# Stick-breaking attention moved to a query-on-partition layout, with a reversed vector scan in place of the triangular matmuls

A Trainium2 kernel in Tile, reviewed for correctness before it was run.

## The reference

~~~python
import math
import jax
import jax.numpy as jnp
from jax import lax
import numpy as np
D_MODEL = 2048
BATCH = 1
SEQ = 256
DEPTH = 1
DIFF_WIDTH = D_MODEL // 2
SB_WIDTH = D_MODEL - DIFF_WIDTH
DIFF_QK_DIM = 64
DIFF_V_DIM = 2 * DIFF_QK_DIM
DIFF_HEADS = DIFF_WIDTH // DIFF_V_DIM
SB_HEAD_DIM = 128
SB_HEADS = SB_WIDTH // SB_HEAD_DIM
D_FF = 4 * D_MODEL
ROPE_THETA = 500000.0
ROPE_FRACTION_DEN = 4
BLOCK_Q = 128
NORM_EPS = 1e-6
NEG_INF = -1e30
PROJ_SPLITS = (
    2 * DIFF_HEADS * DIFF_QK_DIM,
    2 * DIFF_HEADS * DIFF_QK_DIM,
    DIFF_HEADS * DIFF_V_DIM,
    SB_HEADS * SB_HEAD_DIM,
    SB_HEADS * SB_HEAD_DIM,
    SB_HEADS * SB_HEAD_DIM,
)
PROJ_WIDTH = sum(PROJ_SPLITS)
kernel_name = "hymba_diff_stickbreaking_hybrid"
def rmsnorm(x, g):
    xf = x.astype(jnp.float32)
    y = xf * lax.rsqrt(jnp.mean(jnp.square(xf), axis=-1, keepdims=True) + NORM_EPS)
    return (y * g.astype(jnp.float32)).astype(x.dtype)
def partial_rotary(x, pos):
    d = x.shape[-1]
    rot = d // ROPE_FRACTION_DEN
    half = rot // 2
    inv_freq = ROPE_THETA ** (-jnp.arange(0, rot, 2, dtype=jnp.float32) / rot)
    ang = pos.astype(jnp.float32)[:, None] * inv_freq[None, :]
    cos = jnp.cos(ang)[None, :, None, :]
    sin = jnp.sin(ang)[None, :, None, :]
    xr = x[..., :rot].astype(jnp.float32)
    x1, x2 = xr[..., :half], xr[..., half:]
    rotated = jnp.concatenate([x1 * cos - x2 * sin, x2 * cos + x1 * sin], axis=-1)
    return jnp.concatenate([rotated.astype(x.dtype), x[..., rot:]], axis=-1)
def to_blocks(a):
    b, s = a.shape[0], a.shape[1]
    return jnp.swapaxes(a.reshape(b, s // BLOCK_Q, BLOCK_Q, *a.shape[2:]), 0, 1)
def from_blocks(a):
    a = jnp.swapaxes(a, 0, 1)
    return a.reshape(a.shape[0], a.shape[1] * a.shape[2], *a.shape[3:])
def differential_attention(q1, q2, k1, k2, v, lam):
    s_len = q1.shape[1]
    key_pos = jnp.arange(s_len)
    scale = DIFF_QK_DIM ** -0.5
    def block(args):
        qb1, qb2, qpos = args
        causal = key_pos[None, :] <= qpos[:, None]
        def probs(qb, k):
            sc = jnp.einsum("bqhd,bkhd->bhqk", qb, k,
                            preferred_element_type=jnp.float32) * scale
            return jax.nn.softmax(jnp.where(causal, sc, NEG_INF), axis=-1)
        w = probs(qb1, k1) - lam * probs(qb2, k2)
        return jnp.einsum("bhqk,bkhd->bqhd", w.astype(v.dtype), v)
    qpos = jnp.arange(s_len).reshape(-1, BLOCK_Q)
    out = lax.map(block, (to_blocks(q1), to_blocks(q2), qpos))
    return from_blocks(out)
def stick_breaking_attention(q, k, v):
    s_len = q.shape[1]
    key_pos = jnp.arange(s_len)
    scale = SB_HEAD_DIM ** -0.5
    def block(args):
        qb, qpos = args
        strict = key_pos[None, :] < qpos[:, None]
        z = jnp.einsum("bqhd,bkhd->bhqk", qb, k,
                       preferred_element_type=jnp.float32) * scale
        log_beta = jax.nn.log_sigmoid(z)
        log_one_minus = jnp.where(strict, jax.nn.log_sigmoid(-z), 0.0)
        log_stick = lax.cumsum(log_one_minus, axis=3, reverse=True) - log_one_minus
        a = jnp.where(strict, jnp.exp(log_beta + log_stick), 0.0)
        return jnp.einsum("bhqk,bkhd->bqhd", a.astype(v.dtype), v)
    qpos = jnp.arange(s_len).reshape(-1, BLOCK_Q)
    out = lax.map(block, (to_blocks(q), qpos))
    return from_blocks(out)
def setup_inputs(seed: int = 0) -> dict:
    key = jax.random.key(seed)
    ks = jax.random.split(key, 16)
    f32 = jnp.float32
    def normal(k, shape, scale):
        return jax.random.normal(k, shape, f32) * scale
    return {
        "x": normal(ks[0], (BATCH, SEQ, D_MODEL), 1.0),
        "ln1": 1.0 + normal(ks[1], (DEPTH, D_MODEL), 0.02),
        "w_in": normal(ks[2], (DEPTH, D_MODEL, PROJ_WIDTH), D_MODEL ** -0.5),
        "lambda_q1": normal(ks[3], (DEPTH, DIFF_QK_DIM), 0.1),
        "lambda_k1": normal(ks[4], (DEPTH, DIFF_QK_DIM), 0.1),
        "lambda_q2": normal(ks[5], (DEPTH, DIFF_QK_DIM), 0.1),
        "lambda_k2": normal(ks[6], (DEPTH, DIFF_QK_DIM), 0.1),
        "diff_head_norm": 1.0 + normal(ks[7], (DEPTH, DIFF_V_DIM), 0.02),
        "sb_head_norm": 1.0 + normal(ks[8], (DEPTH, SB_HEAD_DIM), 0.02),
        "w_out": normal(ks[9], (DEPTH, DIFF_WIDTH + SB_WIDTH, D_MODEL), (DIFF_WIDTH + SB_WIDTH) ** -0.5),
        "ln2": 1.0 + normal(ks[10], (DEPTH, D_MODEL), 0.02),
        "w_mlp_in": normal(ks[11], (DEPTH, D_MODEL, D_FF), D_MODEL ** -0.5),
        "w_mlp_out": normal(ks[12], (DEPTH, D_FF, D_MODEL), 0.2 * D_FF ** -0.5),
        "ln_f": 1.0 + normal(ks[13], (D_MODEL,), 0.02),
    }
def reference(x, ln1, w_in, lambda_q1, lambda_k1, lambda_q2, lambda_k2,
              diff_head_norm, sb_head_norm, w_out, ln2, w_mlp_in, w_mlp_out, ln_f):
    b, s_len, _ = x.shape
    pos = jnp.arange(s_len)
    split_points = list(np.cumsum(PROJ_SPLITS)[:-1])
    for l in range(DEPTH):
        lam_init = 0.8 - 0.6 * math.exp(-0.3 * l)
        h = rmsnorm(x, ln1[l])
        proj = h @ w_in[l]
        dq, dk, dv, sq, sk, sv = jnp.split(proj, split_points, axis=-1)
        dq = dq.reshape(b, s_len, DIFF_HEADS, 2, DIFF_QK_DIM)
        dk = dk.reshape(b, s_len, DIFF_HEADS, 2, DIFF_QK_DIM)
        q1 = partial_rotary(dq[..., 0, :], pos)
        q2 = partial_rotary(dq[..., 1, :], pos)
        k1 = partial_rotary(dk[..., 0, :], pos)
        k2 = partial_rotary(dk[..., 1, :], pos)
        dv = dv.reshape(b, s_len, DIFF_HEADS, DIFF_V_DIM)
        lam = (jnp.exp(jnp.sum(lambda_q1[l].astype(jnp.float32) * lambda_k1[l].astype(jnp.float32)))
               - jnp.exp(jnp.sum(lambda_q2[l].astype(jnp.float32) * lambda_k2[l].astype(jnp.float32)))
               + lam_init)
        diff_out = differential_attention(q1, q2, k1, k2, dv, lam)
        diff_out = rmsnorm(diff_out, diff_head_norm[l]) * (1.0 - lam_init)
        sq = sq.reshape(b, s_len, SB_HEADS, SB_HEAD_DIM)
        sk = sk.reshape(b, s_len, SB_HEADS, SB_HEAD_DIM)
        sv = sv.reshape(b, s_len, SB_HEADS, SB_HEAD_DIM)
        sb_out = rmsnorm(stick_breaking_attention(sq, sk, sv), sb_head_norm[l])
        mixed = jnp.concatenate([diff_out.reshape(b, s_len, DIFF_WIDTH),
                                 sb_out.reshape(b, s_len, SB_WIDTH)], axis=-1)
        x = x + mixed @ w_out[l]
        h = rmsnorm(x, ln2[l])
        x = x + jnp.square(jax.nn.relu(h @ w_mlp_in[l])) @ w_mlp_out[l]
    return rmsnorm(x, ln_f)
_first_inputs = setup_inputs
def setup_inputs(seed=0):
    import zlib
    import numpy as np
    out = dict(_first_inputs(seed))
    spreads = {}
    factors = {'ln1': 2.785,
     'lambda_q1': 4.798,
     'lambda_k1': 3.482,
     'lambda_q2': 8.0,
     'diff_head_norm': 6.236,
     'sb_head_norm': 5.155,
     'ln2': 8.0,
     'ln_f': 2.775}
    for name, (base, spread) in spreads.items():
        noise = np.random.default_rng([zlib.crc32(name.encode()), seed]).standard_normal(out[name].shape)
        drawn = base * np.exp(spread * noise) if base else spread * noise
        out[name] = jnp.asarray(drawn.astype(out[name].dtype))
    for name, factor in factors.items():
        out[name] = (out[name] * factor).astype(out[name].dtype)
    return out
_narrow_inputs = setup_inputs
def setup_inputs(seed=0):
    out = dict(_narrow_inputs(seed))
    wider = {'lambda_q2': 12.0, 'diff_head_norm': 3.85, 'sb_head_norm': 3.8, 'ln_f': 3.12}
    for name, times in wider.items():
        mean = out[name].mean()
        out[name] = (mean + times * (out[name] - mean)).astype(out[name].dtype)
    return out
_drawn_inputs = setup_inputs
def setup_inputs(seed=0):
    import zlib
    import numpy as np
    out = dict(_drawn_inputs(seed))
    spreads = {}
    factors = {'lambda_q2': 6.33}
    for name, (base, spread) in spreads.items():
        noise = np.random.default_rng([zlib.crc32(name.encode()), seed]).standard_normal(out[name].shape)
        drawn = base * np.exp(spread * noise) if base else spread * noise
        out[name] = jnp.asarray(drawn.astype(out[name].dtype))
    for name, factor in factors.items():
        out[name] = (out[name] * factor).astype(out[name].dtype)
    return out
~~~

## The kernel before

This version passed the check below.

~~~python
import math
from collections import deque
from contextlib import ExitStack
import concourse.bass as bass
import concourse.tile as tile
from concourse import mybir
from concourse.masks import make_identity
from concourse._compat import with_exitstack
F32 = mybir.dt.float32
F32R = mybir.dt.float32r
BF16 = mybir.dt.bfloat16
AF = mybir.ActivationFunctionType
ALU = mybir.AluOpType
AX = mybir.AxisListType
PSUM = bass.MemoryType.PSUM
P = 128
S = 256
D = 2048
DFF = 4 * D
NT = S // P
KT = D // P
NB = 512
CK = 4
HK = 2
HG = 4
EPS = 1e-6
TINY = 1e-36
NEG = -1e30
BIG = 2.0 ** 95
FMAX = 3.4028235e38
LN_IN = 2.0 ** -32
LN_OUT = -16.0 * math.log(2.0)
LAM_INIT = 0.8 - 0.6 * math.exp(-0.3 * 0)
W_BUFS = 3
S_BUFS = 4
START_ORDER = "x0 c0 x1 c1 m0 x2 c2 m1 c3 x3 m2 x4 c4 m3 c5 x5 m4 x6 c6 m5 c7 x7 m6"
WARM0, WARM1 = 5, 4
AHEAD = 3
@with_exitstack
def tile_hybrid_layer(
    ctx: ExitStack,
    tc: tile.TileContext,
    x: bass.AP,
    ln1: bass.AP,
    w_in: bass.AP,
    lambda_q1: bass.AP,
    lambda_k1: bass.AP,
    lambda_q2: bass.AP,
    lambda_k2: bass.AP,
    diff_head_norm: bass.AP,
    sb_head_norm: bass.AP,
    w_out: bass.AP,
    ln2: bass.AP,
    w_mlp_in: bass.AP,
    w_mlp_out: bass.AP,
    ln_f: bass.AP,
    rope: bass.AP,
    out: bass.AP,
):
    nc = tc.nc
    nc.scalar.preload_act_table_set("natural_log_exp_and_others")
    cpool = ctx.enter_context(tc.tile_pool(name="cpool", bufs=1))
    wpool = ctx.enter_context(tc.tile_pool(name="wpool", bufs=W_BUFS))
    spool = ctx.enter_context(tc.tile_pool(name="spool", bufs=S_BUFS))
    apool = ctx.enter_context(tc.tile_pool(name="apool", bufs=16))
    tiny = ctx.enter_context(tc.tile_pool(name="tiny", bufs=4))
    x_v = x[0].rearrange("(t p) c -> p t c", p=P)
    xt = [cpool.tile([P, NT, NB], F32, tag=f"x{nb}", name=f"x{nb}") for nb in range(4)]
    rows1 = cpool.tile([KT, P], F32, name="rows1")
    rows2 = cpool.tile([KT + 2, P], F32, name="rows2")
    lamv = cpool.tile([P, 4, 64], F32, name="lamv")
    rope_t = cpool.tile([P, NT, 2, 16], F32, name="rope_t")
    def small_loads():
        nc.sync.dma_start(rows2[0:KT, :], ln2[0].rearrange("(k p) -> k p", p=P))
        nc.sync.dma_start(rows2[KT:KT + 1, :], diff_head_norm)
        nc.sync.dma_start(rows2[KT + 1:KT + 2, :], sb_head_norm)
        nc.sync.dma_start(rope_t, rope)
        for i, l in enumerate((lambda_q1, lambda_k1, lambda_q2, lambda_k2)):
            nc.sync.dma_start(lamv[:, i, :], l[0].partition_broadcast(P))
    idle = cpool.tile([P, NB], BF16, name="idle")
    nc.vector.memset(idle, 0.0)
    ident = cpool.tile([P, P], F32, name="ident")
    make_identity(nc, ident)
    one_c = cpool.tile([P, 1], F32, name="one_c")
    nc.vector.memset(one_c, 1.0)
    eps_c = cpool.tile([P, 1], F32, name="eps_c")
    nc.vector.memset(eps_c, EPS * LN_IN)
    lnout_c = cpool.tile([P, 1], F32, name="lnout_c")
    nc.vector.memset(lnout_c, LN_OUT)
    three_c = cpool.tile([P, 1], F32, name="three_c")
    nc.vector.memset(three_c, 3.0)
    identb = cpool.tile([P, P], BF16, name="identb")
    nc.gpsimd.tensor_copy(identb, ident)
    negtri = cpool.tile([P, P], F32, name="negtri")
    nc.gpsimd.memset(negtri, -1.0)
    nc.gpsimd.affine_select(out=negtri, in_=negtri, compare_op=ALU.is_ge, fill=0.0,
                            base=0, pattern=[[-1, P]], channel_multiplier=1)
    negone = cpool.tile([P, P], F32, name="negone")
    nc.gpsimd.memset(negone, -1.0)
    dmask = cpool.tile([P, 2 * P], F32, name="dmask")
    smask = cpool.tile([P, 2 * P], BF16, name="smask")
    nc.gpsimd.memset(dmask, 0.0)
    nc.gpsimd.memset(smask, 0.0)
    for seg in (0, 1):
        sl = dmask[:, seg * P:(seg + 1) * P]
        nc.gpsimd.affine_select(out=sl, in_=sl, compare_op=ALU.is_ge, fill=NEG,
                                base=0, pattern=[[-1, P]], channel_multiplier=1)
        sl = smask[:, seg * P:(seg + 1) * P]
        nc.gpsimd.affine_select(out=sl, in_=sl, compare_op=ALU.is_ge, fill=NEG,
                                base=-1, pattern=[[1, P]], channel_multiplier=-1)
    negtri_r = cpool.tile([P, P], F32R, name="negtri_r")
    nc.vector.tensor_copy(negtri_r, negtri)
    def rsqrt_mean(ss, n, width, name, r, eps=EPS, most=FMAX):
        v = tiny.tile([P, n], F32, tag=f"v{n}", name=f"v_{name}")
        nc.vector.tensor_scalar(v, ss, 1.0 / width, eps, op0=ALU.mult, op1=ALU.add)
        nc.vector.tensor_scalar(v, v, TINY, BIG, op0=ALU.max, op1=ALU.min)
        lv = tiny.tile([P, n], F32, tag=f"lv{n}", name=f"lv_{name}")
        nc.scalar.activation(lv, v, AF.Ln, scale=LN_IN)
        r0 = tiny.tile([P, n], F32, tag=f"r0{n}", name=f"r0_{name}")
        nc.scalar.activation(r0, lv, AF.Exp, scale=-0.5, bias=lnout_c)
        a = tiny.tile([P, n], F32, tag=f"a{n}", name=f"a_{name}")
        nc.vector.scalar_tensor_tensor(a, v, -0.5, r0, op0=ALU.mult, op1=ALU.mult)
        nc.vector.tensor_tensor(a, a, r0, op=ALU.mult)
        nc.vector.scalar_tensor_tensor(a, a, 1.5, r0, op0=ALU.add, op1=ALU.mult)
        nc.vector.scalar_tensor_tensor(r, ss, most, a, op0=ALU.is_le, op1=ALU.mult)
    def split_pair(dst, ps, g, per_kt):
        if per_kt:
            for j in range(HK):
                nc.scalar.activation(dst[:, j, 0, :], ps[:, j * S:(j + 1) * S], AF.Copy, scale=g[:, j:j + 1])
            for j in range(HK):
                nc.vector.scalar_tensor_tensor(dst[:, j, 1, :], ps[:, j * S:(j + 1) * S], g[:, j:j + 1],
                                               dst[:, j, 0, :].bitcast(F32),
                                               op0=ALU.mult, op1=ALU.subtract)
        else:
            pv = ps.rearrange("p (k s) -> p k s", k=HK)
            nc.scalar.activation(dst[:, :, 0, :], pv, AF.Copy, scale=g)
            nc.vector.scalar_tensor_tensor(dst[:, :, 1, :], pv, g,
                                           dst[:, :, 0, :].bitcast(F32),
                                           op0=ALU.mult, op1=ALU.subtract)
    jobs = []
    chunks = []
    def add_chunk(view, products, after=None, pools=None):
        c = len(chunks)
        chunks.append(view)
        nh = CK // HK
        for h in range(nh):
            jobs.append((c, h, products, after if h == nh - 1 else None, pools))
    wt = {}
    sp = {}
    mlp = {"n": 0}
    state = {"dma": 0, "conv": 0, "job": 0, "ahead": AHEAD}
    def issue_dma():
        c = state["dma"]
        if c < len(chunks):
            pool = mlp["w"] if "w" in mlp and c % 2 else wpool
            t = pool.tile([P, CK, NB], F32, tag="w", name=f"w{c}")
            if c == 0:
                for h in range(2):
                    cs = slice(h * S, (h + 1) * S)
                    nc.sync.dma_start(xt[0][:, :, cs], x_v[:, :, cs])
                    if h == 0:
                        nc.sync.dma_start(rows1, ln1[0].rearrange("(k p) -> k p", p=P))
                    nc.sync.dma_start(t[:, h * HK:(h + 1) * HK, :], chunks[0][:, h * HK:(h + 1) * HK, :])
            else:
                if c < len(xt):
                    nc.sync.dma_start(xt[c], x_v[:, :, c * NB:(c + 1) * NB])
                step = HK if c == 1 else CK
                for k in range(0, CK, step):
                    ks = slice(k, k + step)
                    nc.sync.dma_start(t[:, ks, :], chunks[c][:, ks, :])
            if c == 3:
                small_loads()
            wt[c] = t
            state["dma"] += 1
    def issue_conv():
        i = state["conv"]
        if i >= len(jobs):
            return
        c, h, _, _, pools = jobs[i]
        state["conv"] += 1
        if c is None:
            return
        w = wt[c][:, h * HK:(h + 1) * HK, :]
        pool = mlp["split"] if "split" in mlp and i % 3 == 2 else spool
        ph, pl = pools or ((pool, "wh"), (pool, "wl"))
        wh = ph[0].tile([P, HK, NB], F32R, tag=ph[1], name=f"wh{i}")
        for j in (range(HK) if i == 0 else (slice(0, HK),)):
            state["wh"] = nc.scalar.copy(wh[:, j], w[:, j])
        wl = pl[0].tile([P, HK, NB], F32R, tag=pl[1], name=f"wl{i}")
        for j in (range(HK) if i == 0 else (slice(0, HK),)):
            state["wl"] = nc.vector.tensor_tensor(wl[:, j], w[:, j], wh[:, j].bitcast(F32), op=ALU.subtract)
        sp[i] = (wh, wl)
        if h == CK // HK - 1:
            del wt[c]
            issue_dma()
    side = deque()
    hooks = {}
    def tick(n=2):
        for task in list(side)[:n]:
            try:
                next(task)
            except StopIteration:
                side.remove(task)
    def run_jobs(upto, nside=3):
        while state["job"] < upto:
            i = state["job"]
            if i in hooks:
                hooks[i]()
            while state["conv"] < min(i + 1 + state["ahead"], len(jobs)):
                issue_conv()
            c, h, products, after, _ = jobs[i]
            products(h, *sp.pop(i, (None, None)))
            if after is not None:
                after()
            tick(nside)
            if n_proj <= i < n_out0:
                tick(nside)
            state["job"] += 1
    def products_acc(get_acc, act, k0, first, last):
        def f(h, wh, wl):
            acc = get_acc()
            for j in range(HK):
                kt = k0 + h * HK + j
                a = act(kt)
                for t in range(NT):
                    st = slice(t * P, (t + 1) * P)
                    s0 = first and h == 0 and j == 0
                    s1 = last and h == CK // HK - 1 and j == HK - 1
                    nc.tensor.matmul(acc[t], a[:, 0, st], wh[:, j, :], start=s0, stop=False)
                    nc.tensor.matmul(acc[t], a[:, 0, st], wl[:, j, :], start=False, stop=False)
                    state["mm"] = nc.tensor.matmul(acc[t], a[:, 1, st], wh[:, j, :], start=False, stop=s1)
        return f
    xs = [None] * (KT // HK)
    mixT = [None] * (KT // HK)
    def act_xs(kt):
        return xs[kt // HK][:, kt % HK]
    def act_mix(kt):
        while mixT[kt // HK] is None:
            tick()
        return mixT[kt // HK][:, kt % HK]
    ps_acc = ctx.enter_context(tc.tile_pool(name="ps_acc", bufs=4, space=PSUM))
    ps_tp = ctx.enter_context(tc.tile_pool(name="ps_tp", bufs=1, space=PSUM))
    attn = ExitStack()
    ap_ = attn.enter_context(tc.tile_pool(name="attn", bufs=2))
    ps_sc = attn.enter_context(tc.tile_pool(name="ps_sc", bufs=1, space=PSUM))
    ps_o = attn.enter_context(tc.tile_pool(name="ps_o", bufs=1, space=PSUM))
    def norm_columns(rows, n, name):
        gps = ps_sc.tile([P, n], F32, tag="sc", name=f"ps_{name}")
        nc.tensor.transpose(gps, rows, ident[:n, :n])
        g = cpool.tile([P, n], F32, name=name)
        nc.vector.tensor_copy(g, gps)
        return g
    gT = {}
    def keep_clock_up(n, name):
        warm = ps_acc.tile([P, NB], F32, tag="acc", name=f"warm_{name}")
        for _ in range(n):
            nc.tensor.matmul(warm, idle[:, :P], idle, start=True, stop=True)
    ghd = cpool.tile([P, 1], F32, name="ghd")
    lamc = cpool.tile([P, 2], F32, name="lamc")
    epsc = cpool.tile([P, 1], F32, name="epsc")
    mostc = cpool.tile([P, 1], F32, name="mostc")
    ss1 = cpool.tile([P, NT, 4], F32, name="ss1")
    rstd1 = cpool.tile([P, NT], F32, name="rstd1")
    rstd_dq = cpool.tile([P, NT], F32, name="rstd_dq")
    rstd_sq = cpool.tile([P, NT], F32, name="rstd_sq")
    def sumsq(dst, src, name):
        junk = cpool.tile([P, NB], F32, tag="junk", name=f"junk_{name}")
        nc.scalar.activation(junk, src, AF.Square, accum_out=dst)
    def x_pair(p2):
        if p2 == 0:
            gT[1] = norm_columns(rows1, KT, "g1T")
        pool, tag = ((ps_tp, "tp"), (ps_o, "o"))[p2 % 2]
        tp = pool.tile([P, HK * S], F32, tag=tag, name=f"xtp{p2}")
        for j in range(HK):
            kt = p2 * HK + j
            for t in range(NT):
                nc.tensor.transpose(tp[:, j * S + t * P:j * S + (t + 1) * P],
                                    xt[kt // 4][:, t, (kt % 4) * P:(kt % 4 + 1) * P], ident)
        if p2 == 0:
            keep_clock_up(WARM1, "b")
        xs[p2] = apool.tile([P, HK, 2, S], F32R, tag="act", name=f"xs{p2}")
        split_pair(xs[p2], tp, gT[1][:, p2 * HK:(p2 + 1) * HK], True)
    def x_norm():
        for nb in range(4):
            for t in range(NT):
                sumsq(ss1[:, t, nb:nb + 1], xt[nb][:, t, :], f"x{nb}{t}")
        ss1t = tiny.tile([P, NT], F32, tag="sst", name="ss1t")
        nc.vector.tensor_reduce(ss1t, ss1, axis=AX.X, op=ALU.add)
        rsqrt_mean(ss1t, NT, D, "rstd1", rstd1)
        nc.vector.tensor_scalar_mul(rstd_dq, rstd1, 64.0 ** -0.5)
        nc.vector.tensor_scalar_mul(rstd_sq, rstd1, 128.0 ** -0.5)
    def parameters():
        g = norm_columns(rows2, KT + 2, "g2T")
        gT[2] = g
        nc.vector.tensor_scalar_mul(ghd, g[:, KT:KT + 1], 1.0 - LAM_INIT)
        lamp = cpool.tile([P, 2, 64], F32, name="lamp")
        nc.vector.tensor_tensor(lamp, lamv[:, 0::2, :], lamv[:, 1::2, :], op=ALU.mult)
        lams = cpool.tile([P, 2], F32, name="lams")
        nc.vector.tensor_reduce(lams, lamp, axis=AX.X, op=ALU.add)
        lame = cpool.tile([P, 2], F32, name="lame")
        nc.scalar.activation(lame, lams, AF.Exp)
        neglam = cpool.tile([P, 1], F32, name="neglam")
        nc.vector.scalar_tensor_tensor(neglam, lame[:, 1:2], -LAM_INIT, lame[:, 0:1],
                                       op0=ALU.add, op1=ALU.subtract)
        size = cpool.tile([P, 1], F32, name="lamsize")
        nc.vector.scalar_tensor_tensor(size, neglam, -1.0, neglam, op0=ALU.mult, op1=ALU.max)
        nc.vector.tensor_scalar_max(size, size, 1.0)
        c = lamc[:, 0:1]
        nc.vector.reciprocal(c, size)
        nc.vector.tensor_tensor(lamc[:, 1:2], neglam, c, op=ALU.mult)
        nc.vector.scalar_tensor_tensor(epsc, c, EPS, c, op0=ALU.mult, op1=ALU.mult)
        nc.vector.scalar_tensor_tensor(mostc, c, FMAX, c, op0=ALU.mult, op1=ALU.mult)
    def x_norm_parameters():
        with ExitStack() as st:
            st.enter_context(tc.issue_after(state["wh"].ins))
            st.enter_context(tc.issue_after(state["wl"].ins))
            st.enter_context(tc.issue_after(state["mm"].ins))
            x_norm()
            parameters()
    hooks[KT // HK - 1] = x_norm_parameters
    def turn(dst, bl, src, engines):
        for t in range(NT):
            nc.vector.transpose(bl[:, t].rearrange("p f (k b) -> p f k b", b=32),
                                src[t].rearrange("p (k f a) -> p f k a", k=4, f=4))
        dv = dst.rearrange("p (t i) k b -> p t i (k b)", t=NT)
        for i in range(4):
            for f in range(4):
                engines[(i * 4 + f) % len(engines)].dma_start(
                    dv[f * 32:(f + 1) * 32, :, i, :], bl[i * 32:(i + 1) * 32, :, f, :])
    grp = {}
    def prep_task(kind):
        src = grp[kind, "src"]
        bl = ap_.tile([P, NT, 4, 4 * 32], F32, tag="bl", name=f"bl_{kind}", bufs=1)
        if kind[0] == "d":
            rotary(src, bl)
        yield
        turned = src.rearrange("p t c -> p (t c)").rearrange("p (i k b) -> p i k b", k=HG, b=32)
        turn(turned, bl, [src[:, t, :] for t in range(NT)], [nc.gpsimd, nc.sync])
        for _ in range(4):
            yield
        dst = ap_.tile([P, HG, S], F32, tag="qkT", name=f"T_{kind}", bufs=4)
        nc.scalar.copy(dst.rearrange("p k (i b) -> p k i b", b=32), turned.rearrange("p i k b -> p k i b"))
        grp[kind] = dst
    def rotary(src, scratch):
        v = src.rearrange("p t (g c) -> p t g c", c=64)
        cs = rope_t[:, :, 0:1, :]
        sn = rope_t[:, :, 1:2, :]
        ro = scratch[:, 0, 0:2, :].rearrange("p t (g c) -> p t g c", c=16)
        rs = scratch[:, 0, 2:4, :].rearrange("p t (g c) -> p t g c", c=16)
        for t in range(NT):
            nc.vector.tensor_tensor(ro[:, t, :, 0:8], v[:, t, :, 8:16],
                                    sn[:, t, :, 0:8].broadcast_to([P, 8, 8]), op=ALU.mult)
            nc.vector.tensor_tensor(ro[:, t, :, 8:16], v[:, t, :, 0:8],
                                    sn[:, t, :, 8:16].broadcast_to([P, 8, 8]), op=ALU.mult)
            nc.vector.tensor_tensor(rs[:, t], v[:, t, :, 0:16],
                                    cs[:, t].broadcast_to([P, 8, 16]), op=ALU.mult)
            nc.vector.tensor_tensor(v[:, t, :, 0:16], ro[:, t], rs[:, t], op=ALU.add)
    def finish_pair(o, g, kt2, name, **norm):
        ov = o.rearrange("p (g c) -> p g c", c=P)
        sq = ap_.tile([P, 4, P], F32, tag="sq", name=f"sq_{name}", bufs=1)
        nc.scalar.activation(sq, ov, AF.Square)
        ss = tiny.tile([P, 4], F32, tag="hss", name=f"hss_{name}")
        nc.vector.tensor_reduce(ss, sq, axis=AX.X, op=ALU.add)
        r = tiny.tile([P, 4], F32, tag="hr", name=f"hr_{name}")
        rsqrt_mean(ss, 4, P, name, r, **norm)
        on = ap_.tile([P, 4, P], F32, tag="on", name=f"on_{name}", bufs=1)
        nc.vector.tensor_tensor(on, ov, r.unsqueeze(2).broadcast_to([P, 4, P]), op=ALU.mult)
        yield
        tp = ps_tp.tile([P, 2 * S], F32, tag="tp", name=f"mtp_{name}")
        for i in range(4):
            nc.tensor.transpose(tp[:, i * P:(i + 1) * P], on[:, i, :], ident)
        yield
        mixT[kt2] = apool.tile([P, HK, 2, S], F32R, tag="act", name=f"mixT{kt2}")
        split_pair(mixT[kt2], tp, g, False)
    def diff_task(gi):
        while f"dk{gi}" not in grp:
            yield
        qT, kT = grp[f"dq{gi}"], grp[f"dk{gi}"]
        wTs = {}
        done = 0
        def values(h):
            v = grp[f"dv{gi}", "src"]
            nm, wT = wTs.pop(h)
            if h % 2 == 0:
                wTs["o"] = ps_o.tile([P, 512], F32, tag="o", name=f"o_{nm}")
            o = wTs["o"]
            pv_products(o, h, [wT[:, S:S + P]], [wT[:, 0:P], wT[:, P:S]], v)
            if h % 2 == 1:
                yield
                yield from finish_pair(o, ghd, (gi * HG + h) // 2, nm, eps=epsc, most=mostc)
        for h in range(HG):
            nm = f"d{gi}{h}"
            sc = ps_sc.tile([P, 2, 512], F32, tag="sc", name=f"sc_{nm}")
            for cs, qs, ks, last in ((slice(0, S), slice(P, S), slice(0, S), False),
                                     (slice(S, S + P), slice(0, P), slice(0, P), True)):
                for m in range(2):
                    dm = slice(m * 64, (m + 1) * 64)
                    nc.tensor.matmul(sc[:, m, cs], qT[dm, h, qs], kT[dm, h, ks],
                                     start=not last, stop=last, skip_group_check=True)
            yield
            nc.vector.tensor_tensor(sc[:, :, P:3 * P], sc[:, :, P:3 * P],
                                    dmask.unsqueeze(1).broadcast_to([P, 2, 2 * P]), op=ALU.add)
            nm4 = tiny.tile([P, 2, 2], F32, tag="nmax", name=f"nmax_{nm}")
            nc.vector.tensor_reduce(nm4[:, 1, :], sc[:, :, 0:S], axis=AX.X, op=ALU.max, negate=True)
            nc.vector.tensor_reduce(nm4[:, 0, :], sc[:, :, S:S + P], axis=AX.X, op=ALU.max, negate=True)
            e = ap_.tile([P, 2, 3 * P], F32, tag="e", name=f"e_{nm}", bufs=2)
            es = tiny.tile([P, 2, 2], F32, tag="es", name=f"es_{nm}")
            segs = {1: slice(0, S), 0: slice(S, S + P)}
            for qt in (1, 0):
                for m in range(2):
                    nc.scalar.activation(e[:, m, segs[qt]], sc[:, m, segs[qt]], AF.Exp,
                                         bias=nm4[:, qt, m:m + 1],
                                         accum_out=es[:, qt, m:m + 1])
            er = tiny.tile([P, 2, 2], F32, tag="er", name=f"er_{nm}")
            nc.vector.reciprocal(er, es)
            nc.vector.tensor_tensor(er, er, lamc.unsqueeze(1).broadcast_to([P, 2, 2]), op=ALU.mult)
            w = e[:, 0, :]
            for qt in (1, 0):
                s = segs[qt]
                nc.vector.tensor_scalar_mul(e[:, 1, s], e[:, 1, s], er[:, qt, 1:2])
                nc.vector.scalar_tensor_tensor(w[:, s], w[:, s], er[:, qt, 0:1], e[:, 1, s],
                                               op0=ALU.mult, op1=ALU.add)
            yield
            tp = ps_tp.tile([P, 2 * S], F32, tag="tp", name=f"wtp_{nm}")
            for i in range(3):
                nc.tensor.transpose(tp[:, i * P:(i + 1) * P], w[:, i * P:(i + 1) * P], ident)
            wT = ap_.tile([P, 3 * P], F32, tag="wT", name=f"wT_{nm}", bufs=4)
            nc.scalar.copy(wT, tp[:, :3 * P])
            wTs[h] = (nm, wT)
            yield
            if (f"dv{gi}", "src") in grp:
                yield from values(done)
                done += 1
        while (f"dv{gi}", "src") not in grp:
            yield
        while done < HG:
            yield from values(done)
            done += 1
    def pv_products(o, h, lhs0, lhs1, v):
        for qt, lhs in ((0, lhs0), (1, lhs1)):
            c0 = ((h % 2) * 2 + qt) * P
            for kb, l in enumerate(lhs):
                nc.tensor.matmul(o[:, c0:c0 + P], l, v[:, kb, h * P:(h + 1) * P],
                                 start=kb == 0, stop=kb == len(lhs) - 1)
    def sb_task(gi):
        while f"sk{gi}" not in grp:
            yield
        qT, kT = grp[f"sq{gi}"], grp[f"sk{gi}"]
        for hp in range(HG // 2):
            nm = f"s{gi}{hp}"
            sc = ps_sc.tile([P, 2, 512], F32, tag="sc", name=f"sc_{nm}")
            for hh in range(2):
                h = hp * 2 + hh
                nc.tensor.matmul(sc[:, hh, P:3 * P], identb, smask, start=True, stop=False,
                                 skip_group_check=True)
                for i, (kb, qt) in enumerate(((0, 1), (0, 0), (1, 1))):
                    nc.tensor.matmul(sc[:, hh, i * P:(i + 1) * P], kT[:, h, kb * P:(kb + 1) * P],
                                     qT[:, h, qt * P:(qt + 1) * P],
                                     start=False, stop=False, skip_group_check=True)
            yield
            z = sc[:, :, :3 * P]
            t = ap_.tile([P, 2, 3 * P], F32, tag="e", name=f"t_{nm}", bufs=2)
            nc.scalar.activation(t, z, AF.Abs)
            nc.scalar.activation(t, t, AF.Exp, scale=-1.0)
            nc.scalar.activation(t, t, AF.Ln, bias=one_c)
            nc.vector.scalar_tensor_tensor(t, z, 0.0, t, op0=ALU.max, op1=ALU.add)
            th = ap_.tile([P, 2, 3 * P], F32R, tag="th", name=f"th_{nm}", bufs=1)
            tl = ap_.tile([P, 2, 3 * P], F32R, tag="tl", name=f"tl_{nm}", bufs=1)
            nc.scalar.copy(th, t)
            nc.vector.tensor_tensor(tl, t, th.bitcast(F32), op=ALU.subtract)
            yield
            yield
            for hh in range(2):
                nc.tensor.matmul(sc[:, hh, 0:P], negone, t[:, hh, 2 * P:3 * P],
                                 start=False, stop=False, skip_group_check=True)
                nc.tensor.matmul(sc[:, hh, 0:3 * P], negtri_r, th[:, hh, :],
                                 start=False, stop=False, skip_group_check=True)
                nc.tensor.matmul(sc[:, hh, 0:3 * P], negtri_r, tl[:, hh, :],
                                 start=False, stop=True, skip_group_check=True)
            yield
            a = ap_.tile([P, 2, 3 * P], F32, tag="e", name=f"a_{nm}", bufs=2)
            nc.scalar.activation(a, z, AF.Exp)
            while (f"sv{gi}", "src") not in grp:
                yield
            yield
            v = grp[f"sv{gi}", "src"]
            o = ps_o.tile([P, 512], F32, tag="o", name=f"o_{nm}")
            for hh in range(2):
                pv_products(o, hp * 2 + hh, [a[:, hh, P:2 * P]], [a[:, hh, 0:P], a[:, hh, 2 * P:3 * P]], v)
            yield
            yield from finish_pair(o, gT[2][:, KT + 1:KT + 2], KT // HK // 2 + (gi * HG + hp * 2) // 2, nm)
    cols = {"dq": 0, "dk": 1024, "dv": 2048, "sq": 3072, "sk": 4096, "sv": 5120}
    order = "dq0 dk0 dv0 sq0 sk0 sv0 dq1 dk1 sq1 sk1 sv1 dv1".split()
    def proj_block(kind):
        c0 = cols[kind[:2]] + int(kind[2]) * NB
        acc = {}
        def get_acc():
            if not acc:
                for t in range(NT):
                    acc[t] = ps_acc.tile([P, NB], F32, tag="acc", name=f"acc_{kind}{t}")
            return acc
        def after():
            isv = kind[1] == "v"
            dst = ap_.tile([P, NT, NB], F32, tag="v" if isv else "qk", name=f"src_{kind}",
                           bufs=2)
            sc_ = {"dq": rstd_dq, "sq": rstd_sq}.get(kind[:2], rstd1)
            for t in range(NT):
                nc.scalar.activation(dst[:, t, :], acc[t], AF.Copy, scale=sc_[:, t:t + 1])
            grp[kind, "src"] = dst
            if not isv:
                side.append(prep_task(kind))
            if kind[:2] == "dk":
                side.append(diff_task(int(kind[2])))
            if kind[:2] == "sk":
                side.append(sb_task(int(kind[2])))
        for c in range(KT // CK):
            view = w_in[0, c * CK * P:(c + 1) * CK * P, c0:c0 + NB].rearrange("(k p) n -> p k n", p=P)
            add_chunk(view, products_acc(get_acc, act_xs, c * CK, c == 0, c == KT // CK - 1),
                      after if c == KT // CK - 1 else None)
    for kind in order:
        proj_block(kind)
    n_proj = len(jobs)
    oacc = {}
    def get_oacc(nb):
        def f():
            if nb not in oacc:
                oacc[nb] = [ps_acc.tile([P, NB], F32, tag="acc", name=f"oacc{nb}{t}") for t in range(NT)]
            return oacc[nb]
        return f
    ss2 = cpool.tile([P, NT, 4], F32, name="ss2")
    xs2 = [None] * (KT // HK)
    def x2_task(nb):
        x2T = mlp["sb"].tile([P, NT * 4, 4, 32], F32, tag="hT", name=f"x2T{nb}", bufs=1)
        bl = mlp["sb"].tile([P, NT, 4, 4 * 32], F32, tag="bl", name=f"x2bl{nb}", bufs=1)
        turn(x2T, bl, [xt[nb][:, t, :] for t in range(NT)], [nc.sync, nc.gpsimd])
        yield
        yield
        for p2 in range(nb * 2, nb * 2 + 2):
            xs2[p2] = apool.tile([P, HK, 2, S], F32R, tag="act", name=f"xs2_{p2}")
            hi = [xs2[p2][:, j, 0, :].rearrange("p (i b) -> p i b", b=32) for j in range(HK)]
            lo = [xs2[p2][:, j, 1, :].rearrange("p (i b) -> p i b", b=32) for j in range(HK)]
            for j in range(HK):
                k, g = p2 % 2 * HK + j, gT[2][:, p2 * HK + j:p2 * HK + j + 1]
                nc.scalar.activation(hi[j], x2T[:, :, k, :], AF.Copy, scale=g)
            for j in range(HK):
                k, g = p2 % 2 * HK + j, gT[2][:, p2 * HK + j:p2 * HK + j + 1]
                nc.vector.scalar_tensor_tensor(lo[j], x2T[:, :, k, :], g, hi[j].bitcast(F32),
                                               op0=ALU.mult, op1=ALU.subtract)
            yield
    def oafter(nb):
        def f():
            for t in range(NT):
                nc.vector.tensor_tensor(xt[nb][:, t, :], xt[nb][:, t, :], oacc[nb][t], op=ALU.add)
            side.append(x2_task(nb))
            for t in range(NT):
                sumsq(ss2[:, t, nb:nb + 1], xt[nb][:, t, :], f"x2{nb}{t}")
        return f
    def out_chunk(nb, c, first, last):
        view = w_out[0, c * CK * P:(c + 1) * CK * P, nb * NB:(nb + 1) * NB].rearrange("(k p) n -> p k n", p=P)
        add_chunk(view, products_acc(get_oacc(nb), act_mix, c * CK, first, last),
                  oafter(nb) if last else None)
    ready = (0, 2, 3, 1)
    for c0, c1 in ((0, 2), (2, 3), (3, 4)):
        for nb in (0, 1):
            for i in range(c0, c1):
                out_chunk(nb, ready[i], i == 0, i == len(ready) - 1)
        if c1 == 3:
            n_out0 = len(jobs)
    for nb in (2, 3):
        for c in range(KT // CK):
            out_chunk(nb, c, c == 0, c == KT // CK - 1)
    n_out = len(jobs)
    def act_xs2(kt):
        while xs2[kt // HK] is None:
            tick()
        return xs2[kt // HK][:, kt % HK]
    def bank(name):
        i = mlp["n"] % 7
        mlp["n"] += 1
        pool = mlp["ps"] if i < 3 else ps_acc
        return pool.tile([P, NB], F32, tag="acc", name=name)
    FQ = 4
    FG = DFF // FQ // NB
    aT = {}
    ss3 = cpool.tile([P, NT, 5], F32, name="ss3")
    rs2 = {}
    def in_group(q, g):
        f0 = (q * FG + g) * NB
        acc = {}
        def get_acc():
            if not acc:
                for t in range(NT):
                    acc[t] = bank(f"ia{q}{g}{t}")
            return acc
        def turn_task():
            hT = mlp["sb"].tile([P, NT * 4, 4, 32], F32, tag="hT", name=f"hT{q}{g}", bufs=1)
            bl = mlp["sb"].tile([P, NT, 4, 4 * 32], F32, tag="bl", name=f"bl{q}{g}", bufs=1)
            turn(hT, bl, [acc[t] for t in range(NT)], [nc.sync, nc.gpsimd])
            yield
            nc.vector.scalar_tensor_tensor(hT, hT, 0.0, hT, op0=ALU.max, op1=ALU.mult)
            for kk in range(2):
                pair = apool.tile([P, HK, 2, S], F32R, tag="act", name=f"aT{q}{g}{kk}")
                s = hT[:, :, kk * 2:kk * 2 + 2, :].rearrange("p i k b -> p k i b")
                hi = pair[:, :, 0, :].rearrange("p k (i b) -> p k i b", b=32)
                lo = pair[:, :, 1, :].rearrange("p k (i b) -> p k i b", b=32)
                nc.scalar.copy(hi, s)
                nc.vector.tensor_tensor(lo, s, hi.bitcast(F32), op=ALU.subtract)
                aT[q, g * 2 + kk] = pair
                yield
        def after():
            side.append(turn_task())
            tick(1)
        for c in range(KT // CK):
            view = w_mlp_in[0, c * CK * P:(c + 1) * CK * P, f0:f0 + NB].rearrange("(k p) n -> p k n", p=P)
            add_chunk(view, products_acc(get_acc, act_xs2, c * CK, c == 0, c == KT // CK - 1),
                      after if c == KT // CK - 1 else None)
    def out_group(q, nb):
        acc = {}
        def get_acc():
            if not acc:
                for t in range(NT):
                    acc[t] = bank(f"ma{q}{nb}{t}")
            return acc
        def act(kt):
            while (q, kt // 2) not in aT:
                tick()
            return aT[q, kt // 2][:, kt % 2]
        def after():
            for t in range(NT):
                residual(nb, t, acc[t], slice(0, NB))
                if q == FQ - 1:
                    square_sum(nb, t, slice(0, NB), nb)
                    nc.vector.tensor_tensor(xt[nb][:, t, :], xt[nb][:, t, :],
                                            lnf_t[:, nb * NB:(nb + 1) * NB], op=ALU.mult)
        r0 = q * (DFF // FQ)
        views = [w_mlp_out[0, r0 + c * CK * P:r0 + (c + 1) * CK * P,
                           nb * NB:(nb + 1) * NB].rearrange("(k p) n -> p k n", p=P)
                 for c in range(KT // CK)]
        if (q, nb) != (FQ - 1, 3):
            for c in range(KT // CK):
                add_chunk(views[c], products_acc(get_acc, act, c * CK, c == 0, c == KT // CK - 1),
                          after if c == KT // CK - 1 else None)
            return
        kept = {}
        half = NB // 2
        def passes(o, t, cs, kt, w):
            a = act(kt)
            wh, wl = w
            st = slice(t * P, (t + 1) * P)
            j = kt % HK
            nc.tensor.matmul(o, a[:, 0, st], wh[:, j, cs], start=kt == 0, stop=False)
            nc.tensor.matmul(o, a[:, 0, st], wl[:, j, cs], start=False, stop=False)
            nc.tensor.matmul(o, a[:, 1, st], wh[:, j, cs], start=False, stop=kt == KT - 1)
        def first_token_tile(c):
            def f(h, wh, wl):
                kept[c * (CK // HK) + h] = (wh, wl)
                for j in range(HK):
                    passes(get_acc()[0], 0, slice(0, NB), c * CK + h * HK + j, (wh, wl))
            return f
        def first_done():
            residual(nb, 0, acc[0], slice(0, NB))
            base = square_base(0, nb)
            square_sum(nb, 0, slice(0, NB), nb)
            finish_tokens(0, base)
        def second_token_tile(hc):
            def f(h, wh, wl):
                o = acc[1] if hc == 0 else bank("ma_last")
                cs = slice(hc * half, (hc + 1) * half)
                for kt in range(KT):
                    passes(o[:, :half], 1, cs, kt, kept[kt // HK])
                residual(nb, 1, o[:, :half], cs)
                if hc == 1:
                    base = square_base(1, nb + 1)
                square_sum(nb, 1, cs, nb + hc)
                if hc == 1:
                    finish_tokens(1, base)
            return f
        act_tag = (apool, "act")
        for c in range(KT // CK):
            add_chunk(views[c], first_token_tile(c), first_done if c == KT // CK - 1 else None,
                      (act_tag, act_tag) if c < 2 else None)
        for hc in range(2):
            jobs.append((None, 0, second_token_tile(hc), None, None))
    def residual(nb, t, acc, cs):
        y = xt[nb][:, t, cs]
        nc.vector.scalar_tensor_tensor(y, acc, rs2["r"][:, t:t + 1], y, op0=ALU.mult, op1=ALU.add)
    def square_sum(nb, t, cs, i):
        y = xt[nb][:, t, cs]
        junk = cpool.tile([P, NB], F32, tag="junk", name=f"junk3{nb}{t}{i}")
        nc.scalar.activation(junk[:, cs], y, AF.Square, accum_out=ss3[:, t, i:i + 1])
    def square_base(t, n):
        b = tiny.tile([P, 1], F32, tag="sqb", name=f"sqb{t}")
        nc.vector.tensor_reduce(b, ss3[:, t, 0:n], axis=AX.X, op=ALU.add)
        return b
    def finish_tokens(t, base):
        last = ss3[:, t, 3 + t:4 + t]
        vm = tiny.tile([P, 1], F32, tag="fvm", name=f"fvm{t}")
        nc.vector.tensor_scalar(vm, last, base, BIG, op0=ALU.add, op1=ALU.min)
        lv = tiny.tile([P, 1], F32, tag="flv", name=f"flv{t}")
        nc.scalar.activation(lv, vm, AF.Ln, bias=eps_c, scale=LN_IN / D)
        r0 = tiny.tile([P, 1], F32, tag="fr0", name=f"fr0{t}")
        nc.scalar.activation(r0, lv, AF.Exp, scale=-0.5, bias=lnout_c)
        v = tiny.tile([P, 1], F32, tag="fv", name=f"fv{t}")
        nc.vector.tensor_scalar(v, vm, 1.0 / D, EPS, op0=ALU.mult, op1=ALU.add)
        ok = tiny.tile([P, 1], F32, tag="fok", name=f"fok{t}")
        nc.vector.tensor_scalar(ok, last, base, FMAX, op0=ALU.add, op1=ALU.is_le)
        nc.vector.tensor_scalar_mul(ok, ok, -0.5)
        a = tiny.tile([P, 1], F32, tag="fa", name=f"fa{t}")
        nc.vector.tensor_tensor(a, v, r0, op=ALU.mult)
        nc.vector.scalar_tensor_tensor(a, a, r0, three_c, op0=ALU.mult, op1=ALU.subtract)
        rf = cpool.tile([P, 1], F32, tag=f"rf{t}", name=f"rf{t}")
        nc.vector.scalar_tensor_tensor(rf, a, r0, ok, op0=ALU.mult, op1=ALU.mult)
        o_v = out[0, t * P:(t + 1) * P, :]
        h = NB // 2
        pieces = [(nc.vector, 0, 0, h), (nc.scalar, 1, 0, NB), (nc.vector, 0, h, NB), (nc.vector, 2, 0, NB),
                  (nc.vector, 3, 0, NB)]
        for eng, nb, c0, c1 in pieces:
            y = xt[nb][:, t, c0:c1]
            cs = slice(nb * NB + c0, nb * NB + c1)
            if nb == 3:
                nc.vector.scalar_tensor_tensor(y, y, rf, lnf_t[:, cs], op0=ALU.mult, op1=ALU.mult)
            elif eng is nc.scalar:
                nc.scalar.activation(y, y, AF.Copy, scale=rf)
            else:
                nc.vector.tensor_scalar_mul(y, y, rf)
            (nc.scalar if eng is nc.scalar else nc.sync).dma_start(o_v[:, cs], y)
    for q in range(FQ):
        for g in range(FG):
            in_group(q, g)
        for nb in range(4):
            out_group(q, nb)
    for _ in range(W_BUFS):
        issue_dma()
    with tc.manual_schedule(engines={mybir.EngineType.PE, mybir.EngineType.Activation, mybir.EngineType.DVE}):
        state["ahead"] = 0
        keep_clock_up(WARM0, "a")
        for step in START_ORDER.split():
            {"x": x_pair, "c": lambda i: issue_conv(), "m": lambda i: run_jobs(i + 1)}[step[0]](int(step[1]))
    state["ahead"] = AHEAD
    run_jobs(n_out0)
    while any(m is None for m in mixT):
        tick()
    attn.close()
    mlp["sb"] = ctx.enter_context(tc.tile_pool(name="mlp_sb", bufs=3))
    mlp["ps"] = ctx.enter_context(tc.tile_pool(name="mlp_ps", bufs=3, space=PSUM))
    lnf_t = mlp["sb"].tile([P, D], F32, tag="lnf", name="lnf_t", bufs=1)
    nc.sync.dma_start(lnf_t, ln_f.partition_broadcast(P))
    mlp["w"] = ctx.enter_context(tc.tile_pool(name="mlp_w", bufs=W_BUFS))
    gap = ctx.enter_context(tc.tile_pool(name="mlp_gap", bufs=1))
    gap.tile([P, 352], F32, name="mlp_gap")
    mlp["split"] = ctx.enter_context(tc.tile_pool(name="mlp_split", bufs=2))
    for _ in range(W_BUFS):
        issue_dma()
    state["ahead"] = AHEAD + 2
    run_jobs(n_out)
    ss2t = cpool.tile([P, NT], F32, name="ss2t")
    nc.vector.tensor_reduce(ss2t, ss2, axis=AX.X, op=ALU.add)
    rr2 = cpool.tile([P, NT], F32, name="rr2")
    nc.vector.tensor_scalar(rr2, ss2t, 1.0 / D, EPS, op0=ALU.mult, op1=ALU.add)
    nc.vector.reciprocal(rr2, rr2)
    rs2["r"] = rr2
    run_jobs(len(jobs))
def _rope_table():
    import numpy as np
    inv = np.float32(500000.0) ** (-np.arange(0, 16, 2, dtype=np.float32) / np.float32(16))
    ang = np.arange(S, dtype=np.float32)[:, None] * inv.astype(np.float32)[None, :]
    c, s = np.cos(ang.astype(np.float64)), np.sin(ang.astype(np.float64))
    t = np.stack([np.concatenate([c, c], 1), np.concatenate([-s, s], 1)], 1).astype(np.float32)
    return np.ascontiguousarray(t.reshape(NT, P, 2, 16).transpose(1, 0, 2, 3))
_INS = ['x', 'ln1', 'w_in', 'lambda_q1', 'lambda_k1', 'lambda_q2', 'lambda_k2', 'diff_head_norm',
        'sb_head_norm', 'w_out', 'ln2', 'w_mlp_in', 'w_mlp_out', 'ln_f']
_OUTS = [((1, 256, 2048), 'float32')]
def kernel(**inputs):
    import numpy as _np
    import concourse.bacc as _bacc
    import concourse.tile as _tile
    from concourse import mybir as _mybir
    from concourse.bass_utils import run_bass_kernel_spmd as _run
    nc = _bacc.Bacc("TRN2", target_bir_lowering=False, num_devices=1)
    arrays, args = {}, []
    tensors = [(name, inputs[name]) for name in _INS] + [("rope", _rope_table())]
    for name, a in tensors:
        a = _np.ascontiguousarray(a)
        arrays[f"in_{name}_dram"] = a
        args.append(nc.dram_tensor(f"in_{name}_dram", a.shape, _mybir.dt.from_np(a.dtype), kind="ExternalInput").ap())
    for i, (shape, dtype) in enumerate(_OUTS):
        dt = _mybir.dt.from_np(_np.dtype(dtype))
        args.append(nc.dram_tensor(f"out_{i}_dram", shape, dt, kind="ExternalOutput").ap())
    with _tile.TileContext(nc, schedule_with_timeline_sim=True) as tc:
        tile_hybrid_layer(tc, *args)
    r = _run(nc, [arrays], core_ids=[0])
    got = tuple(r.results[0][f"out_{i}_dram"] for i in range(len(_OUTS)))
    return got[0]
~~~

## The change

The change puts the stick-breaking scores in the layout the differential heads already use, with queries on partitions and keys along the free axis. The suffix sum of softplus becomes a reversed `tensor_tensor_scan` on VectorE, so the negative-triangle matmuls, the high/low split of softplus and their constant matrices go away. The weights are then transposed on TensorE through the shared `tp` bank into `aT` tiles and multiplied with the values through `pv_products`. The strict mask becomes an fp32 tile added to the scores, built in the same loop as the causal mask.

~~~diff
--- before.py
+++ after.py
@@ -88,29 +88,17 @@
     lnout_c = cpool.tile([P, 1], F32, name="lnout_c")
     nc.vector.memset(lnout_c, LN_OUT)
     three_c = cpool.tile([P, 1], F32, name="three_c")
     nc.vector.memset(three_c, 3.0)
-    identb = cpool.tile([P, P], BF16, name="identb")
-    nc.gpsimd.tensor_copy(identb, ident)
-    negtri = cpool.tile([P, P], F32, name="negtri")
-    nc.gpsimd.memset(negtri, -1.0)
-    nc.gpsimd.affine_select(out=negtri, in_=negtri, compare_op=ALU.is_ge, fill=0.0,
-                            base=0, pattern=[[-1, P]], channel_multiplier=1)
-    negone = cpool.tile([P, P], F32, name="negone")
-    nc.gpsimd.memset(negone, -1.0)
     dmask = cpool.tile([P, 2 * P], F32, name="dmask")
-    smask = cpool.tile([P, 2 * P], BF16, name="smask")
+    smask = cpool.tile([P, 2 * P], F32, name="smask")
     nc.gpsimd.memset(dmask, 0.0)
     nc.gpsimd.memset(smask, 0.0)
     for seg in (0, 1):
-        sl = dmask[:, seg * P:(seg + 1) * P]
-        nc.gpsimd.affine_select(out=sl, in_=sl, compare_op=ALU.is_ge, fill=NEG,
-                                base=0, pattern=[[-1, P]], channel_multiplier=1)
-        sl = smask[:, seg * P:(seg + 1) * P]
-        nc.gpsimd.affine_select(out=sl, in_=sl, compare_op=ALU.is_ge, fill=NEG,
-                                base=-1, pattern=[[1, P]], channel_multiplier=-1)
-    negtri_r = cpool.tile([P, P], F32R, name="negtri_r")
-    nc.vector.tensor_copy(negtri_r, negtri)
+        for mask, base in ((dmask, 0), (smask, -1)):
+            sl = mask[:, seg * P:(seg + 1) * P]
+            nc.gpsimd.affine_select(out=sl, in_=sl, compare_op=ALU.is_ge, fill=NEG,
+                                    base=base, pattern=[[-1, P]], channel_multiplier=1)
     def rsqrt_mean(ss, n, width, name, r, eps=EPS, most=FMAX):
         v = tiny.tile([P, n], F32, tag=f"v{n}", name=f"v_{name}")
         nc.vector.tensor_scalar(v, ss, 1.0 / width, eps, op0=ALU.mult, op1=ALU.add)
         nc.vector.tensor_scalar(v, v, TINY, BIG, op0=ALU.max, op1=ALU.min)
@@ -450,44 +438,43 @@
             nm = f"s{gi}{hp}"
             sc = ps_sc.tile([P, 2, 512], F32, tag="sc", name=f"sc_{nm}")
             for hh in range(2):
                 h = hp * 2 + hh
-                nc.tensor.matmul(sc[:, hh, P:3 * P], identb, smask, start=True, stop=False,
-                                 skip_group_check=True)
-                for i, (kb, qt) in enumerate(((0, 1), (0, 0), (1, 1))):
-                    nc.tensor.matmul(sc[:, hh, i * P:(i + 1) * P], kT[:, h, kb * P:(kb + 1) * P],
-                                     qT[:, h, qt * P:(qt + 1) * P],
-                                     start=False, stop=False, skip_group_check=True)
-            yield
+                nc.tensor.matmul(sc[:, hh, 0:S], qT[:, h, P:S], kT[:, h, 0:S],
+                                 start=True, stop=False, skip_group_check=True)
+                nc.tensor.matmul(sc[:, hh, S:S + P], qT[:, h, 0:P], kT[:, h, 0:P],
+                                 start=False, stop=True, skip_group_check=True)
+            yield
+            nc.vector.tensor_tensor(sc[:, :, P:3 * P], sc[:, :, P:3 * P],
+                                    smask.unsqueeze(1).broadcast_to([P, 2, 2 * P]), op=ALU.add)
             z = sc[:, :, :3 * P]
             t = ap_.tile([P, 2, 3 * P], F32, tag="e", name=f"t_{nm}", bufs=2)
             nc.scalar.activation(t, z, AF.Abs)
             nc.scalar.activation(t, t, AF.Exp, scale=-1.0)
             nc.scalar.activation(t, t, AF.Ln, bias=one_c)
-            nc.vector.scalar_tensor_tensor(t, z, 0.0, t, op0=ALU.max, op1=ALU.add)
-            th = ap_.tile([P, 2, 3 * P], F32R, tag="th", name=f"th_{nm}", bufs=1)
-            tl = ap_.tile([P, 2, 3 * P], F32R, tag="tl", name=f"tl_{nm}", bufs=1)
-            nc.scalar.copy(th, t)
-            nc.vector.tensor_tensor(tl, t, th.bitcast(F32), op=ALU.subtract)
-            yield
-            yield
+            u = ap_.tile([P, 2, 3 * P], F32, tag="th", name=f"u_{nm}", bufs=1)
+            nc.scalar.activation(u, z, AF.Relu)
+            yield
+            a = ap_.tile([P, 2, 3 * P], F32, tag="tl", name=f"a_{nm}", bufs=1)
             for hh in range(2):
-                nc.tensor.matmul(sc[:, hh, 0:P], negone, t[:, hh, 2 * P:3 * P],
-                                 start=False, stop=False, skip_group_check=True)
-                nc.tensor.matmul(sc[:, hh, 0:3 * P], negtri_r, th[:, hh, :],
-                                 start=False, stop=False, skip_group_check=True)
-                nc.tensor.matmul(sc[:, hh, 0:3 * P], negtri_r, tl[:, hh, :],
-                                 start=False, stop=True, skip_group_check=True)
-            yield
-            a = ap_.tile([P, 2, 3 * P], F32, tag="e", name=f"a_{nm}", bufs=2)
-            nc.scalar.activation(a, z, AF.Exp)
+                for s in (slice(0, S), slice(S, S + P)):
+                    nc.vector.tensor_tensor_scan(a[:, hh, s][:, ::-1], u[:, hh, s][:, ::-1], t[:, hh, s][:, ::-1],
+                                                 0.0, op0=ALU.add, op1=ALU.add)
+            nc.vector.tensor_tensor(a, z, a, op=ALU.subtract)
+            nc.scalar.activation(a, a, AF.Exp)
+            yield
             while (f"sv{gi}", "src") not in grp:
                 yield
-            yield
             v = grp[f"sv{gi}", "src"]
             o = ps_o.tile([P, 512], F32, tag="o", name=f"o_{nm}")
             for hh in range(2):
-                pv_products(o, hp * 2 + hh, [a[:, hh, P:2 * P]], [a[:, hh, 0:P], a[:, hh, 2 * P:3 * P]], v)
+                tp = ps_tp.tile([P, 2 * S], F32, tag="tp", name=f"atp_{nm}{hh}")
+                for i in range(3):
+                    nc.tensor.transpose(tp[:, i * P:(i + 1) * P], a[:, hh, i * P:(i + 1) * P], ident)
+                aT = ap_.tile([P, 3 * P], F32, tag="wT", name=f"aT_{nm}{hh}", bufs=4)
+                nc.scalar.copy(aT, tp[:, :3 * P])
+                yield
+                pv_products(o, hp * 2 + hh, [aT[:, S:S + P]], [aT[:, 0:P], aT[:, P:S]], v)
             yield
             yield from finish_pair(o, gT[2][:, KT + 1:KT + 2], KT // HK // 2 + (gi * HG + hp * 2) // 2, nm)
     cols = {"dq": 0, "dk": 1024, "dv": 2048, "sq": 3072, "sk": 4096, "sv": 5120}
     order = "dq0 dk0 dv0 sq0 sk0 sv0 dq1 dk1 sq1 sk1 sv1 dv1".split()
~~~

## The check

The check is the build for the chip, then a run in the instruction-level simulator with its race detector on. The run must end, and the outputs must be finite and agree with the reference within bounds. The ways it can end:

A. it passes
B. a data race: two accesses to the same memory (SBUF, PSUM or DRAM) that nothing orders, a PSUM bank conflict among them
C. a semaphore race: a wait that different increments can meet, or an increment or clear that is not ordered with a wait and can change what the wait sees
D. deadlock or hang: instructions wait on each other for ever, whether the build finds the cycle, the simulator stops, or the run times out
E. NaN or inf turns up in an output or on the way
F. wrong values: finite, but they differ from the reference by more than the check allows
G. a read of memory that was never written or still holds another tile's data, or an access out of bounds
H. the build refuses the kernel: no space, an operand or instruction that the hardware rules do not allow, or a check of the builder such as low-precision accumulation
I. the chip stops the program with an error

## The review, before the run

**Mathematics.** `u + t` is relu(z) + ln(1 + exp(-|z|)), which is softplus(z). The scan runs from the last key to the first with start 0.0 and gives the inclusive suffix sum. `z - a` is then log_beta + log_stick. Masked entries have z near -1e30, so they add 0 to the sum and their final exp is 0. Safe.

**Mask and layout.** `base=-1, pattern=[[-1, P]], channel_multiplier=1` keeps p - f - 1 >= 0, that is key < query. Columns P:2P are query block 1 on its diagonal and 2P:3P are query block 0. `[aT[:, S:S+P]]` and `[aT[:, 0:P], aT[:, P:S]]` match those segments. Safe.

**PSUM flags.** In each `sc[:, hh]` bank the first matmul has `start=True`. The second goes to other columns, whose written-bits that start cleared, so it overwrites. This is the pattern in `diff_task`. The VectorE add into PSUM is fp32, and `a = z - a` has one PSUM input. Safe.

**Builder rules.** `u`, `t` and `a` are fp32 and start at partition 0. `th` and `tl` keep their byte size. Relu is a filler function present in every activation table set. The removed constants have no other reader. The `[:, ::-1]` views are the one construct the old kernel does not exercise; VectorE permits step -1.

**Slots of tag `wT`.** This place deserves the least trust. `aT` is allocated with `tag="wT"`, `bufs=4`, the ring that `diff_task` uses for its transposed weights. `diff_task` keeps a `wT` per head until the value projection exists: `if (f"dv{gi}", "src") in grp`. In group 1 the order is `dq1 dk1 sq1 sk1 sv1 dv1`, so `dv1` comes last.

Each kind takes 8 jobs, and `tick(3)` advances each of at most three side tasks once per job:

- `dk1` ends at job 63. Its `prep_task` needs six ticks, so diff1 starts its scores at job 68.
- diff1 writes `wT_d10` at job 70, `wT_d11` at 73, `wT_d12` at 76 and `wT_d13` at 79. `dv1` exists only at the end of job 95, so all four slots stay held.
- `sk1` ends at job 79 and its prep finishes at 84, when sb1 computes scores. It masks at 85 and scans at 86.
- At job 87 `sv1` appears, and sb1 transposes into `tp` and writes `aT_s100`. This is a fifth live tile in four slots.
- At job 88 sb1 emits the first write of `o_s10`. diff1's first `values` call, with the first write of `o_d10`, comes only at job 95.

The cycle follows. `aT_s100` needs a `wT` slot, the earliest being that of `wT_d10`. Freeing it needs the `pv_products` into `o_d10`. `ps_o` has `bufs=1`, and tiles of one tag are first written in code order, so `o_d10` waits until `o_s10` is written and released. `o_s10` is written by matmuls that read `aT_s100`.

Reordering other ready work cannot break this. The `dv1` projection may run early, but `o_d10` still stands behind `o_s10`. The old code put no stick-breaking tile in `wT`, so four slots sufficed there.

**Group 0.** `dv0` is ready at job 23 and diff0 ends at job 38. The first `aT` comes at job 47 with the ring empty, and sb0 ends at job 60, before `wT_d10`. No cycle.

**Other rings.** `tp` has one slot, and each use is followed by its copy or split; it stalls only behind the blocked `aT` copy. `e`, `th` and `tl` are released in order. `sc` is released after `a = z - a`. `qkT` holds four tiles, as before.

**Races.** Every access goes through Tile tiles, so dependencies and semaphores are generated. No manual waits were added.

The build's slot allocation should find no instruction able to proceed and report the deadlock before any simulation.

Chances: A 6%, B 1%, C 1%, D 83%, E 1%, F 2%, G 1%, H 4%, I 1%.

Forecast: D

## The result

The version deadlocked.

~~~text
DeadlockException: Deadlock detected!
Tile atp_s101_2545 (needed by I-2546, InstMatmult from kernel.py::472) is waiting for a slot of tag 'tp' of pool 'ps_tp' (bufs=1); all of that tag's slots are held by atp_s100_2516.
Tile aT_s100_2520 (needed by I-2521, InstTensorCopy from kernel.py::474) is waiting for a slot of tag 'wT' of pool 'attn' (bufs=4); all of that tag's slots are held by wT_d10_2067, wT_d11_2169, wT_d12_2249, wT_d13_2332.
Tile a_s11_2695 (needed by I-2696, InstTensorScalarPtr from kernel.py::460) is waiting for a slot of tag 'tl' of pool 'attn' (bufs=1); all of that tag's slots are held by a_s10_2489.
Tile wh108_2993 (needed by I-2994, InstTensorCopy from kernel.py::176) is waiting for a slot of tag 'wh' of pool 'spool' (bufs=4); all of that tag's slots are held by wh104_2925, wh105_2941, wh106_2959, wh107_2975.
Tile w57_3013 (needed by I-3014, InstDMACopy from kernel.py::158) is waiting for a slot of tag 'w' of pool 'wpool' (bufs=3); all of that tag's slots are held by w54_2909, w55_2945, w56_2979.
If the tiles on a line above must be live at the same time, raise bufs= for their tag or give some of them another tag.
  line 776, in kernel: with _tile.TileContext(nc, schedule_with_timeline_sim=True) as tc:
~~~

## The repair

A later version passed the same check. Against the failing version:

~~~diff
--- before.py
+++ after.py
@@ -466,11 +466,12 @@
                 yield
             v = grp[f"sv{gi}", "src"]
             o = ps_o.tile([P, 512], F32, tag="o", name=f"o_{nm}")
+            aT2 = ap_.tile([P, 2, 3 * P], F32, tag="th", name=f"aT_{nm}", bufs=1)
             for hh in range(2):
                 tp = ps_tp.tile([P, 2 * S], F32, tag="tp", name=f"atp_{nm}{hh}")
                 for i in range(3):
                     nc.tensor.transpose(tp[:, i * P:(i + 1) * P], a[:, hh, i * P:(i + 1) * P], ident)
-                aT = ap_.tile([P, 3 * P], F32, tag="wT", name=f"aT_{nm}{hh}", bufs=4)
+                aT = aT2[:, hh, :]
                 nc.scalar.copy(aT, tp[:, :3 * P])
                 yield
                 pv_products(o, hp * 2 + hh, [aT[:, S:S + P]], [aT[:, 0:P], aT[:, P:S]], v)
~~~

## Which parts matter

Each of these was run through the same check:

- only the part of the repair at lines 469 to 469 (from `for hh in range(2):`) of the failing version: deadlocked, as before

## Why

**The lines.** The new stick-breaking code allocates `aT = ap_.tile([P, 3 * P], F32, tag="wT", name=f"aT_{nm}{hh}", bufs=4)`. Tag `wT` already belongs to `diff_task`, which writes one such tile per head. `diff_task` reads those tiles only in `values`, and `values` is called only once `(f"dv{gi}", "src")` is in `grp`: the `if` in the head loop and the `while` after it both test this.

**Code order in group 1.** Each projection kind is 8 jobs. The order `dq1 dk1 sq1 sk1 sv1 dv1` puts `dk1` at jobs 56–63, `sk1` at 72–79, `sv1` at 80–87 and `dv1` at 88–95. Side tasks advance once per job here.

1. `diff_task(1)` writes `wT_d10` to `wT_d13` in the ticks of jobs 70, 73, 76 and 79. Those are all four heads, and all four slots.
2. `sb_task(1)` transposes into `atp_s100` and copies into `aT_s100` in the tick of job 87.
3. In the tick of job 88 it emits the first write of `o_s10`, which reads `aT_s100`, and then allocates `atp_s101`.
4. In the tick of job 95 `diff_task(1)` emits the first write of `o_d10`, which is the first reader of `wT_d10`.

The number suffixes of the tiles in the message rise in the same order.

**The cycle.** The holders `wT_d10` to `wT_d13` come first in the code and `aT_s100` comes after them, so `aT_s100` waits for a slot. The earliest release is the `pv_products` call into `o_d10`. Tag `o` of `ps_o` has `bufs=1`, and tiles of one tag are first written in code order. So `o_d10` stands behind `o_s10`, and `o_s10` needs `aT_s100`.

The message prints the `wT` edge but not the `o` edge. That fits a free `o` slot which `o_d10` may not take out of turn: every tag that this message lists is full.

**The other lines are consequences.**

- `atp_s101` waits for `atp_s100`, whose only reader is the blocked copy.
- `a_s11` comes after `a_s10`, which the second half's transposes must still read.
- `wh104` is the split of job 104, the first output job on chunk 3 (kt 12–15). It reads `mixT[6]`, which `finish_pair` of `s10` fills (4 + (4 + 0)/2 = 6). It therefore stays held, and `wh108` and `w57` queue up behind.

Since `wh103` and earlier are no longer held, the `dv1` projection's products had been scheduled. The missing values projection is therefore not what kept `wT_d10` alive.

**The repair.** `aT = aT2[:, hh, :]` takes the stick-breaking tile out of `wT`, which again serves four differential heads with four slots, as in the version that passed. `aT2` uses tag `th`, whose previous tile `u` is last read by the scans. These come before the transposes in the data flow, so the slot comes free. The next `u` follows `aT2`'s last reader in the code, because `yield from finish_pair` ends the trip. No cycle is left, and `th` does not grow because the shape is the same. This is a cure, not a silencing.

The part run with only the inserted `aT2` line deadlocked as before. An allocation that is never written takes no slot, and `aT` still came from `wT`. The replaced `aT` line decides, and `aT2` is what it needs.

The mask, the scores, the Relu, the reversed scan and the `tp` ring are unchanged in the version that passed.

**Not settled.** Raising `bufs` of `wT` to 5, or of `tp`, was not run. By the code, a second `tp` slot would leave the cycle in place. Whether SBUF has room for a fifth `wT` is not shown. What sharing `th` costs in overlap between head pairs was not run.

## On a chip

The fault never reaches a chip: the build's slot allocation stops with `DeadlockException`, so there is no program to load. This rests on the tool message and the code. It is not merely a strict check, because with these slots and this write order no valid schedule exists.

## The review in hindsight

The review chose D and named the cause, the tag and the blocked tile. The deciding step was to ask who else uses `tag="wT"` and how long that user keeps its tiles: "`dv1` exists only at the end of job 95, so all four slots stay held." The printed holders are exactly the four it listed, and the waiter is its `aT_s100`.

The second necessary step was the `o` ring: "`o_d10` waits until `o_s10` is written and released." Without it the case would stay open, because the scheduler may run the `dv1` projection early. The message indicates that it did, since the weight splits had advanced to job 107 in four slots, so the products up to job 103 had been scheduled. The review had closed that escape: "The `dv1` projection may run early, but `o_d10` still stands behind `o_s10`."

Its remark that `tp` "stalls only behind the blocked `aT` copy" matches the first tile line of the message. It also cleared the reversed scan and the mask, and the later passing version keeps both unchanged. The result shows no flaw in the deadlock argument. One remark beside it was too narrow: the `[:, ::-1]` views are not the one new construct, since the old kernel uses neither `tensor_tensor_scan` nor `AF.Relu`.

## What to carry to other kernels

When a change allocates a tile under a tag that another task already uses, list every tile of that tag that is live at that point in code order, and find the instruction that frees the first one. Then check whether that instruction must wait for something the new tile feeds, including through the first-write order of a different one-slot tag. Work through every group of the loop: here group 0 has its values before the new tile is needed, while group 1 loads `dv1` last. In a deadlock message with many lines, look for the line whose holders come earlier in the code and are freed only by later code; full rings behind it can be mere consequences.
